# A change to a kernel

A Trainium2 kernel in Tile for eight cores. Each change is traced through the code before it is run; then its result is given, and at the end why.

## The reference

~~~python
import jax, jax.numpy as jnp
from jax import lax
import numpy as np
D_MODEL = 2048
BATCH = 1
SEQ = 512
DEPTH = 1
CHUNK = 64
MIX_WIDTH = D_MODEL
POOL_WIDTH = MIX_WIDTH // 2
POOL_WINDOWS = (2, 4, 8, 16)
POOL_GROUP = POOL_WIDTH // len(POOL_WINDOWS)
HGRN_WIDTH = MIX_WIDTH - POOL_WIDTH
HGRN_HEAD_DIM = 128
HGRN_HEADS = HGRN_WIDTH // HGRN_HEAD_DIM
IN_WIDTH = POOL_WIDTH + 4 * HGRN_WIDTH
D_FF = 4 * D_MODEL
EPS = 1e-6
kernel_name = "hybrid_pool_hgrn2_sandwich_block"
def rmsnorm(x, w):
    xf = x.astype(jnp.float32)
    r = xf * lax.rsqrt(jnp.mean(xf * xf, axis=-1, keepdims=True) + EPS)
    return (r * w.astype(jnp.float32)).astype(x.dtype)
def pool_mixer(u, pool_w, pool_b, pool_scale):
    B, S, _ = u.shape
    uf = u.astype(jnp.float32)
    c = jnp.cumsum(uf, axis=1)
    pos = jnp.arange(S)
    outs = []
    for j, w in enumerate(POOL_WINDOWS):
        sl = slice(j * POOL_GROUP, (j + 1) * POOL_GROUP)
        cj = c[..., sl]
        shifted = jnp.pad(cj, ((0, 0), (w, 0), (0, 0)))[:, :S]
        cnt = jnp.minimum(pos + 1, w).astype(jnp.float32)[None, :, None]
        dj = ((cj - shifted) / cnt - uf[..., sl]).astype(u.dtype)
        outs.append(dj @ pool_w[j] + pool_b[j])
    return jnp.concatenate(outs, axis=-1) * pool_scale
def hgrn2_chunk_scan(q, k, v, logf):
    B, S, H, Dk = q.shape
    Dv = v.shape[-1]
    N = S // CHUNK
    def to_chunks(a):
        return a.reshape(B, N, CHUNK, H, a.shape[-1]).transpose(1, 0, 3, 2, 4)
    causal = jnp.tril(jnp.ones((CHUNK, CHUNK), dtype=bool))[None, None, :, :, None]
    def step(state, inp):
        q_c, k_c, v_c, g_c = inp
        b = jnp.cumsum(g_c, axis=2)
        o_inter = jnp.einsum('bhtd,bhde->bhte', q_c * jnp.exp(b), state)
        diff = b[:, :, :, None, :] - b[:, :, None, :, :]
        decay = jnp.exp(jnp.where(causal, diff, -jnp.inf))
        scores = jnp.einsum('bhtd,bhsd,bhtsd->bhts', q_c, k_c, decay)
        o_intra = jnp.einsum('bhts,bhse->bhte', scores, v_c)
        b_last = b[:, :, -1:, :]
        new_state = jnp.exp(b_last[:, :, 0, :])[..., None] * state + jnp.einsum(
            'bhsd,bhse->bhde', k_c * jnp.exp(b_last - b), v_c)
        return new_state, o_inter + o_intra
    init = jnp.zeros((B, H, Dk, Dv), jnp.float32)
    _, o = lax.scan(step, init, (to_chunks(q), to_chunks(k), to_chunks(v), to_chunks(logf)))
    return o.transpose(1, 0, 3, 2, 4).reshape(B, S, H, Dv)
def hgrn2_mixer(q, f_pre, i, g, lb, norm_w):
    B, S, _ = q.shape
    shp = (B, S, HGRN_HEADS, HGRN_HEAD_DIM)
    qf = q.astype(jnp.float32).reshape(shp)
    vf = i.astype(jnp.float32).reshape(shp)
    sig = jax.nn.sigmoid(f_pre.astype(jnp.float32)).reshape(shp)
    lbh = lb.reshape(HGRN_HEADS, HGRN_HEAD_DIM)
    f = lbh + (1.0 - lbh) * sig
    k = (1.0 - lbh) * (1.0 - sig)
    o = hgrn2_chunk_scan(qf, k, vf, jnp.log(f))
    o = o * jax.nn.sigmoid(g.astype(jnp.float32)).reshape(shp)
    o = o * lax.rsqrt(jnp.mean(o * o, axis=-1, keepdims=True) + EPS)
    o = o * norm_w.astype(jnp.float32).reshape(HGRN_HEADS, HGRN_HEAD_DIM)
    return o.reshape(B, S, HGRN_WIDTH).astype(q.dtype)
def setup_float32(seed: int = 0) -> dict:
    key = jax.random.key(0)
    ks = jax.random.split(key, 16)
    f32 = jnp.float32
    nrm = lambda k, s, sc: jax.random.normal(k, s, f32) * sc
    gain = lambda k, s: 1.0 + 0.05 * jax.random.normal(k, s, f32)
    return {
        "x": jax.random.normal(ks[0], (BATCH, SEQ, D_MODEL), f32),
        "w_in": nrm(ks[1], (DEPTH, D_MODEL, IN_WIDTH), D_MODEL ** -0.5),
        "pool_w": nrm(ks[2], (DEPTH, len(POOL_WINDOWS), POOL_GROUP, POOL_GROUP), POOL_GROUP ** -0.5),
        "pool_b": nrm(ks[3], (DEPTH, len(POOL_WINDOWS), POOL_GROUP), 0.02),
        "pool_scale": gain(ks[4], (DEPTH, POOL_WIDTH)),
        "lb_logits": nrm(ks[5], (DEPTH + 1, HGRN_WIDTH), 0.5),
        "hgrn_norm_w": gain(ks[6], (DEPTH, HGRN_WIDTH)),
        "w_out": nrm(ks[7], (DEPTH, MIX_WIDTH, D_MODEL), MIX_WIDTH ** -0.5),
        "norm_mix_pre": gain(ks[8], (DEPTH, D_MODEL)),
        "norm_mix_post": gain(ks[9], (DEPTH, D_MODEL)),
        "norm_mlp_pre": gain(ks[10], (DEPTH, D_MODEL)),
        "norm_mlp_post": gain(ks[11], (DEPTH, D_MODEL)),
        "w_mlp_in": nrm(ks[12], (DEPTH, D_MODEL, D_FF), D_MODEL ** -0.5),
        "w_mlp_out": nrm(ks[13], (DEPTH, D_FF, D_MODEL), D_FF ** -0.5),
    }
def reference_float32(x, w_in, pool_w, pool_b, pool_scale, lb_logits, hgrn_norm_w, w_out,
              norm_mix_pre, norm_mix_post, norm_mlp_pre, norm_mlp_post,
              w_mlp_in, w_mlp_out):
    lb_all = jnp.cumsum(jax.nn.softmax(lb_logits.astype(jnp.float32), axis=0), axis=0)
    P, H4 = POOL_WIDTH, HGRN_WIDTH
    for l in range(DEPTH):
        h = rmsnorm(x, norm_mix_pre[l])
        proj = h @ w_in[l]
        u_pool = proj[..., :P]
        q = proj[..., P:P + H4]
        f_pre = proj[..., P + H4:P + 2 * H4]
        i = proj[..., P + 2 * H4:P + 3 * H4]
        g = proj[..., P + 3 * H4:P + 4 * H4]
        y_pool = pool_mixer(u_pool, pool_w[l], pool_b[l], pool_scale[l])
        y_hgrn = hgrn2_mixer(q, f_pre, i, g, lb_all[l], hgrn_norm_w[l])
        mix = jnp.concatenate([y_pool, y_hgrn], axis=-1) @ w_out[l]
        x = x + rmsnorm(mix, norm_mix_post[l])
        h = rmsnorm(x, norm_mlp_pre[l])
        ff = jnp.square(jax.nn.relu(h @ w_mlp_in[l])) @ w_mlp_out[l]
        x = x + rmsnorm(ff, norm_mlp_post[l])
    return x
_drawn_inputs = setup_float32
def setup_float32(seed=0):
    import zlib
    import numpy as np
    out = dict(_drawn_inputs(seed))
    spreads = {}
    factors = {'pool_b': 5.34}
    for name, (base, spread) in spreads.items():
        noise = np.random.default_rng([zlib.crc32(name.encode()), seed]).standard_normal(out[name].shape)
        drawn = base * np.exp(spread * noise) if base else spread * noise
        out[name] = __import__('jax').numpy.asarray(drawn.astype(out[name].dtype))
    for name, factor in factors.items():
        out[name] = (out[name] * factor).astype(out[name].dtype)
    return out
def setup_inputs():
    return {k: jnp.asarray(v).astype(jnp.bfloat16) for k, v in setup_float32(0).items()}
def reference(**inputs):
    out = reference_float32(**{k: v.astype(jnp.float32) for k, v in inputs.items()})
    return jax.tree.map(lambda v: v.astype(jnp.bfloat16), out)
~~~

## The kernel

This version passes the check below. Parts that the changes do not touch are left out, as marked.

~~~python
import numpy as np
import ml_dtypes
import concourse.bass as bass
from concourse import mybir
ALL = ("core_a", "core_b", "hbm")
GROUPS = [list(range(8))]
BF = mybir.dt.bfloat16
F32 = mybir.dt.float32
ACT = mybir.ActivationFunctionType
ALU = mybir.AluOpType
EPS = 1e-6
LN_EXP_SET = 6
def input_shard_spec():
    return {
        "x": (None, ALL, None),
        "pool_w": (None, ("core_a", "core_b"), None, "hbm"),
        "pool_b": (None, ("core_a", "core_b"), "hbm"),
        "pool_scale": (None, ALL),
        "lb_logits": (None, ALL),
        "hgrn_norm_w": (None, ALL),
        "w_out": (None, None, ALL),
        "norm_mix_post": (None, ALL),
        "norm_mlp_pre": (None, ALL),
        "norm_mlp_post": (None, ALL),
        "w_mlp_in": (None, None, ALL),
        "w_mlp_out": (None, None, ALL),
    }
def _tables():
    i = np.arange(128)
    bands = []
    for core in range(8):
        w = 2 ** (core // 2 + 1)
        d = i[None, :] - i[:, None]
        diag = ((d >= 0) & (d < w)) / w - (d == 0)
        prev = (d + 128 < w) / w
        cnt = np.minimum(i + 1, w)[None, :]
        first = ((d >= 0) & (d < w)) / cnt - (d == 0)
        bands.append(np.concatenate([diag, prev, first], axis=1))
    to = lambda a: np.asarray(a, dtype=np.float32).astype(ml_dtypes.bfloat16)
    return to(np.stack(bands))
def kernel(tc, ins, outs):
    nc = tc.nc
    v, s, g, pe = nc.vector, nc.scalar, nc.gpsimd, nc.tensor
    out = outs[0]
    band_np = _tables()
    band_d = nc.inline_tensor(band_np, name="band_table")
    pid = nc.partition_id()
    ET = mybir.EngineType
    with (
        tc.sbuf_pool(name="keep", bufs=1) as keep,
        tc.psum_pool(name="acc", bufs=5) as pacc,
        tc.psum_pool(name="pss", bufs=3) as pss,
    ):
        xrow = keep.tile([64, 2048], BF, name="xrow", tag="xrow")
        nc.scalar.dma_start(out=xrow[:], in_=ins["x"][0])
        vt0 = keep.tile([18, 128], BF, name="vt0")
        nc.scalar.dma_start(out=vt0[0:16], in_=ins["norm_mix_pre"][0].rearrange("(k p) -> k p", p=128))
        nc.scalar.add_instruction(
            mybir.InstLoadActFuncSet(name=nc.get_next_instruction_name(), act_func_set_id=LN_EXP_SET, ins=[], outs=[])
        )
        nc.scalar.dma_start(out=vt0[16:18], in_=ins["lb_logits"][:, :])
        ident_t = keep.tile([128, 128], BF, name="ident")
        ident = ident_t[:]
        g.memset(ident, 1.0)
        g.affine_select(
            out=ident, in_=ident, pattern=[[-1, 128]], compare_op=ALU.is_equal, fill=0.0, base=0, channel_multiplier=1
        )
        cons = keep.tile([128, 128], BF, name="cons")
        scr = keep.tile([1, 64], BF, name="scr")
        gates = [0]
        def gate(ap):
            n = gates[0]
            gates[0] += 1
            nc.sync.dma_start(out=scr[0:1, 4 * n : 4 * n + 4], in_=ap)
        win = keep.tile([128, 16, 640], BF, name="win", tag="win")
        wv = ins["w_in"][0].rearrange("(k p) (s c) -> p k s c", p=128, s=5)
        my = bass.ds(pid * 128, 128)
        F_, Q_, G_, U_, I_ = 0, 128, 256, 384, 512
        SEC = {F_: 2, Q_: 1, G_: 4, U_: 0, I_: 3}
        def load_win(dst, c):
            ks = slice(4 * c, 4 * c + 4)
            nc.sync.dma_start(out=win[:, ks, dst : dst + 128], in_=wv[:, ks, SEC[dst], my])
        xw = keep.tile([128, 16, 512], BF, name="xw")
        xtr = keep.tile([128, 8, 2, 64], BF, name="xtr")
        rrow = keep.tile([1, 2, 8, 64], BF, name="rrow")
        ra = [keep.tile([128, 2, 8, 256], BF, name=f"ra{h}") for h in range(2)]
        zr = [keep.tile([128, 2, 8, 256], BF, name=f"zr{h}") for h in range(2)]
        st = [keep.tile([8, 256], BF, name=f"st{h}") for h in range(2)]
        xst = [keep.tile([128, 8, 2], F32, name=f"xst{h}") for h in range(2)]
        fst = [keep.tile([128, 8, 2 if i == 3 else 1], F32, name=f"fst{i}") for i in range(4)]
        x2all = keep.tile([128, 8, 256], BF, name="x2all")
        fresh = [keep.tile([128, 8, 2, 256], BF, name=f"fresh{i}") for i in range(4)]
        xwf = xw[:].rearrange("p a b -> p (a b)")
        pair = lambda ap: ap.rearrange("p (r n t) -> p r n t", r=8, n=2)
        raf = [t[:].rearrange("p a b c -> p (a b c)") for t in ra]
        ffr = [
            [pair(raf[0]), pair(xwf[:, 0:4096]), pair(xwf[:, 4096:8192]), fresh[0][:]],
            [pair(raf[1]), fresh[1][:], fresh[2][:], fresh[3][:]],
        ]
        rd = [fresh[h][:].rearrange("p r n t -> p (r n t)")[:, 0:2048].rearrange("p (r t) -> p r t", r=8) for h in range(2)]
        fin = [zr[i // 2][:, i % 2] for i in range(4)]
        ident32 = keep.tile([128, 128], F32, name="ident32")
        v.tensor_copy(out=ident32[:], in_=ident)
        one8 = keep.tile([8, 128], BF, name="one8")
        v.memset(one8[:], 1.0)
        mean8 = keep.tile([8, 128], BF, name="mean8")
        v.memset(mean8[:], 1.0 / 2048)
        eps_t = keep.tile([128, 1], F32, name="eps_t")
        v.memset(eps_t[:], EPS)
        def rsqrt(o, i, scale):
            s.activation(o, i, ACT.Ln, bias=eps_t[0 : i.shape[0]], scale=scale)
            s.activation(o, o, ACT.Exp, scale=-0.5)
        with tc.collective(
            replica_groups=GROUPS,
            shared_outs=[t[:] for t in (xw, xtr, rrow, *ra, *zr, x2all, *st, *xst, *fst, *fresh)],
            sems=34,
        ) as cc, tc.manual_schedule(engines={ET.PE, ET.Activation, ET.DVE, ET.Pool, ET.SP}):
            sems = list(cc.sems)
            def send(dst, src, pat, kind="repeat"):
                sem = sems.pop(0)
                inc = cc.remote_dma_broadcast_einops(dst, src, remote_sem=sem, **{kind: pat})
                cc.wait_inc(sem, inc, acquire=[dst])
            with tc.sbuf_pool(name="hg", bufs=1) as hg:
                T = lambda n, dt=F32, shape=(128, 512), **k: hg.tile(list(shape), dt, name=n, **k)
                for c in range(4):
                    load_win(F_, c)
                k128 = T("k128", BF, (128, 4, 128))
                q128 = T("q128", BF, (128, 4, 128))
                k64 = T("k64", BF, (128, 4, 256))
                one = keep.tile([128, 1], BF, name="one")
                g.memset(one[:], 1.0)
                avg_t = keep.tile([128, 128], BF, name="avg_t")
                g.memset(avg_t[:], 1.0 / 128)
                avg = avg_t[:]
                for t in (k128, q128, k64):
                    g.memset(t[:], 0.0)
                g.memset(cons[:], 1.0)
                g.affine_select(
                    out=cons[:], in_=cons[:], pattern=[[1, 128]], compare_op=ALU.is_ge, fill=0.0, base=0, channel_multiplier=-1
                )
                g.affine_select(
                    out=cons[:], in_=cons[:], pattern=[[-16, 8], [0, 16]], compare_op=ALU.is_ge, fill=0.0, base=0,
                    channel_multiplier=1,
                )
                rr = T("rr", F32, (64, 1))
                junk = T("junk", BF, (64, 2048), tag="k32")
                s.activation(junk[:], xrow[:], ACT.Square, accum_out=rr[:])
                rsqrt(rr[:], rr[:], 1.0 / 2048)
                xtl = keep.tile([128, 16, 64], BF, name="xtl", tag="xtl")
                xraw = keep.tile([128, 16, 64], BF, name="xraw", tag="xraw")
                praw = pss.tile([128, 16, 64], BF, name="praw", tag="ps")
                pv0 = pss.tile([128, 18], BF, name="pv0", tag="ps")
                for k in range(16):
                    pe.transpose(praw[:, k, :], xrow[:, 128 * k : 128 * k + 128], ident[0:64, 0:64])
                    if k == 3:
                        pe.transpose(pv0[:], vt0[:], ident[0:18, 0:18])
                wpre = keep.tile([128, 18], F32, name="wpre")
                v.tensor_copy(out=wpre[:], in_=pv0[:])
                def gather_x(ks):
                    send(
                        xw[:, ks, :].rearrange("p k (r t) -> p k r t", r=8), xtl[:, ks, :], "R p k t -> S p k R t",
                    )
                XP = (slice(0, 4), slice(4, 9), slice(9, 14), slice(14, 16))
                for ks in XP:
                    v.tensor_tensor(
                        out=xtl[:, ks, :], in0=praw[:, ks, :],
                        in1=wpre[:, ks].unsqueeze(2).to_broadcast([128, ks.stop - ks.start, 64]), op=ALU.mult,
                    )
                    if ks in XP[:2]:
                        gather_x(ks)
                warm = pacc.tile([128, 512], F32, name="warm", tag="acc")
                def warm_up(n):
                    for _ in range(n):
                        pe.matmul(warm[:], k128[:, 0, :], k128[:].rearrange("p a b -> p (a b)"), start=True, stop=True)
                warm_up(3)
                prow = pss.tile([1, 64], F32, name="prow", tag="ps")
                pe.transpose(prow[:], rr[:], ident32[0:64, 0:64])
                rhl = keep.tile([1, 2, 64], BF, name="rhl")
                warm_up(4)
                v.tensor_copy(out=rhl[:, 0, :], in_=prow[:])
                v.tensor_tensor(out=rhl[:, 1, :], in0=prow[:], in1=rhl[:, 0, :], op=ALU.subtract)
                send(rrow[:], rhl[:], "R p n t -> S p n R t")
                gather_x(XP[2])
                gather_x(XP[3])
                for c in range(4):
                    s.copy(out=xraw[:, 4 * c : 4 * c + 4, :], in_=praw[:, 4 * c : 4 * c + 4, :])
                vt = keep.tile([7, 128], BF, name="vt")
                row = 0
                voff = {}
                for name, src, n in (
                    ("hnw", ins["hgrn_norm_w"][0], 1),
                    ("pb", ins["pool_b"].rearrange("a g c -> (a g c)"), 1),
                    ("ps", ins["pool_scale"][0], 1),
                    ("wpost", ins["norm_mix_post"][0], 2),
                    ("wmpre", ins["norm_mlp_pre"][0], 2),
                ):
                    nc.sync.dma_start(out=vt[row : row + n], in_=src.rearrange("(k p) -> k p", p=128))
                    voff[name] = slice(row, row + n)
                    row += n
                gate(rhl[0:1, 1, 0:4])
                for half in range(2):
                    nc.sync.dma_start(
                        out=win[:, 2 * half : 2 * half + 2, Q_ : Q_ + 128], in_=wv[:, 2 * half : 2 * half + 2, SEC[Q_], my]
                    )
                for c in range(1, 4):
                    load_win(Q_, c)
                for c in range(4):
                    load_win(U_, c)
                band = keep.tile([128, 384], BF, name="band")
                nc.sync.dma_start(out=band[:], in_=band_d[bass.ds(pid, 1)].rearrange("o p f -> (o p) f"))
                for c in range(4):
                    load_win(G_, c)
                pw = keep.tile([128, 2, 128], BF, name="pw")
                nc.sync.dma_start(out=pw[:], in_=ins["pool_w"][0, 0].rearrange("(a p) c -> p a c", p=128))
                mask = cons[:]
                for c in range(4):
                    load_win(I_, c)
                wo = keep.tile([128, 16, 256], BF, name="wo")
                wov = ins["w_out"][0].rearrange("(k p) c -> p k c", p=128)
                def load_wo(c):
                    nc.sync.dma_start(out=wo[:, 8 * c : 8 * c + 8], in_=wov[:, 8 * c : 8 * c + 8])
                k32 = T("k32", BF, (128, 4, 512), tag="k32")
                v.memset(k32[:], 0.0)
                lbl = T("lbl", F32, (128, 8))
                v.tensor_tensor(out=lbl[:, 2:3], in0=wpre[:, 16:17], in1=wpre[:, 17:18], op=ALU.max)
                v.tensor_scalar(out=lbl[:, 0:2], in0=wpre[:, 16:18], scalar1=lbl[:, 2:3], scalar2=None, op0=ALU.subtract)
                s.activation(lbl[:, 3:5], lbl[:, 0:2], ACT.Exp)
                v.tensor_tensor(out=lbl[:, 5:6], in0=lbl[:, 3:4], in1=lbl[:, 4:5], op=ALU.add)
                s.activation(lbl[:, 6:7], lbl[:, 5:6], ACT.Ln)
                lb = T("lb_", F32, (128, 1))
                v.reciprocal(out=lb[:], in_=lbl[:, 5:6])
                v.tensor_tensor(out=lb[:], in0=lb[:], in1=lbl[:, 3:4], op=ALU.mult)
                v.tensor_tensor(out=lbl[:, 7:8], in0=lbl[:, 1:2], in1=lbl[:, 6:7], op=ALU.subtract)
                ln1mlb = lbl[:, 7:8]
                def project(dst, hooks={}):
                    p = pacc.tile([128, 512], F32, name=f"p{dst}", tag="acc")
                    for k in range(16):
                        pe.matmul(p[:], win[:, k, dst : dst + 128], xw[:, k, :], start=k == 0, stop=k == 15)
                        if k in hooks:
                            hooks[k]()
                    return p
                R = T("R")
                rc = keep.tile([128, 4], F32, name="rc")
                def row_factors():
                    rps = pacc.tile([128, 512], F32, name="rps", tag="acc")
                    flat = rrow[:].rearrange("p n r t -> p n (r t)")
                    for n in range(2):
                        pe.matmul(rps[:], one8[0:1, :], flat[:, n, :], start=n == 0, stop=n == 1)
                    s.copy(out=R[:], in_=rps[:])
                def column_factors():
                    rcp = pss.tile([128, 4], F32, name="rcp", tag="ps")
                    flat = rrow[:].rearrange("p n r t -> p n (r t)")
                    for i in range(4):
                        for n in range(2):
                            pe.matmul(rcp[:, i : i + 1], flat[:, n, 128 * i : 128 * i + 128], one8[0:1, 0:1], start=n == 0, stop=n == 1)
                    s.copy(out=rc[:], in_=rcp[:])
                pf = project(F_, {8: lambda: (row_factors(), column_factors())})
                zf = T("zf", tag="zf")
                e = T("e", tag="e")
# ... lines 260 to 263 left out
                kk = T("kk", BF)
                halves = [slice(0, 256), slice(256, 512)]
                for hs in halves:
                    v.tensor_tensor(out=zf[:, hs], in0=pf[:, hs], in1=R[:, hs], op=ALU.mult)
                for hs in halves:
                    v.tensor_scalar(out=zf[:, hs], in0=zf[:, hs], scalar1=-80.0, scalar2=None, op0=ALU.max)
                for hs in halves:
                    s.activation(e[:, hs], zf[:, hs], ACT.Exp, scale=-1.0)
                for hs in halves:
                    s.activation(l1[:, hs], e[:, hs], ACT.Ln, bias=1.0)
                    s.activation(l0[:, hs], e[:, hs], ACT.Ln, bias=1.0, scale=lb[:])
                    g.tensor_tensor(out=kt[:, hs], in0=zf[:, hs], in1=l1[:, hs], op=ALU.add)
                    v.tensor_tensor(out=l0[:, hs], in0=l0[:, hs], in1=l1[:, hs], op=ALU.subtract)
                    v.tensor_tensor_scan(
                        out=b[:, hs], data0=one[:, 0:1].to_broadcast([128, 256]), data1=l0[:, hs],
                        initial=b[:, 255:256] if hs.start else 0.0, op0=ALU.mult, op1=ALU.add,
                    )
                for hs in halves:
                    s.activation(kk[:, hs], kt[:, hs], ACT.Exp, bias=ln1mlb, scale=-1.0)
                nm = T("nm", F32, (128, 4))
                v.tensor_scalar(out=nm[:], in0=b[:, 127:512:128], scalar1=-1.0, scalar2=None, op0=ALU.mult)
                pq = project(Q_)
                sg = T("sg", tag="e")
                zg = T("zg", tag="zf")
                pg = [None, None]
                def gate_mm(h, ks=range(16)):
                    if 0 in ks:
                        pg[h] = pacc.tile([128, 256], F32, name="pg", tag="acc")
                    for k in ks:
                        pe.matmul(
                            pg[h][:], win[:, k, G_ : G_ + 128], xw[:, k, 256 * h : 256 * h + 256],
                            start=k == 0, stop=k == 15,
                        )
                def gate_in(h):
                    hs = slice(256 * h, 256 * h + 256)
                    v.tensor_tensor(out=zg[:, hs], in0=pg[h][:], in1=R[:, hs], op=ALU.mult)
                    v.tensor_scalar(out=zg[:, hs], in0=zg[:, hs], scalar1=-80.0, scalar2=None, op0=ALU.max)
                def sigmoid(h):
                    hs = slice(256 * h, 256 * h + 256)
                    s.activation(sg[:, hs], zg[:, hs], ACT.Exp, scale=-1.0)
                    s.activation(sg[:, hs], sg[:, hs], ACT.Ln, bias=1.0)
                    s.activation(sg[:, hs], sg[:, hs], ACT.Exp, scale=-1.0)
# ... lines 306 to 308 left out
                def project_nat(h, sec, cs_=range(4)):
                    if 0 in cs_:
                        ui[h, sec] = pacc.tile([128, 2, 128], F32, name="ui", tag="acc")
                    for c in cs_:
                        for k in range(4 * c, 4 * c + 4):
                            for j in range(2):
                                t0 = 256 * h + 128 * j
                                pe.matmul(
                                    ui[h, sec][:, j, :], xw[:, k, t0 : t0 + 128], win[:, k, sec : sec + 128],
                                    start=k == 0 and j == 0, stop=k == 15, skip_group_check=True,
                                )
                def scale_nat(h, sec, eng):
                    dst = uv[:, int(sec == I_), 2 * h : 2 * h + 2, :]
                    if eng is v:
                        v.tensor_tensor(
                            out=dst, in0=ui[h, sec][:],
                            in1=rc[:, 2 * h : 2 * h + 2].unsqueeze(2).to_broadcast([128, 2, 128]), op=ALU.mult,
                        )
                    else:
                        for j in range(2):
                            s.mul(out=dst[:, j, :], in_=ui[h, sec][:, j, :], mul=rc[:, 2 * h + j : 2 * h + j + 1])
                project_nat(0, U_)
                gate_mm(0, range(0, 7))
                og, sq, ds_, rn, ys, pn, po, pd, pps = ([None, None] for _ in range(9))
                def pool(h):
                    pd[h] = pss.tile([128, 256], F32, name="pd", tag="ps")
                    for j in range(2):
                        t = 2 * h + j
                        o = pd[h][:, 128 * j : 128 * j + 128]
                        pe.matmul(o, un[:, t, :], band[:, 0:128] if t else band[:, 256:384], start=True, stop=t == 0)
                        if t:
                            pe.matmul(o, un[:, t - 1, :], band[:, 128:256], start=False, stop=True)
                    ds_[h] = T("ds_", BF, (128, 256), bufs=2)
                    if h:
                        v.tensor_copy(out=ds_[h][:], in_=pd[h][:])
                    else:
                        s.copy(out=ds_[h][:], in_=pd[h][:])
                    if h:
                        send_pool(h)
                def send_pool(h):
                    send(rd[h], ds_[h][:], "R p t -> S p R t")
                def pool_mix(h):
                    pp = pss.tile([128, 256], F32, name="pp", tag="ps")
                    for a in range(2):
                        pe.matmul(pp[:], pw[:, a, :], rd[h][:, bass.ds(pid // 2 * 2 + a, 1), :], start=a == 0, stop=a == 1)
                    pps[h] = T("pps", BF, (128, 256), bufs=2)
                    v.tensor_scalar(out=pps[h][:], in0=pp[:], scalar1=pbias, scalar2=pscale, op0=ALU.add, op1=ALU.mult)
                    send(ra[h][:, 0], pps[h][:], "R p t -> S p R t")
                dd, ex, ql = {}, {}, {}
                def diff(L):
                    n, c = 512 // L, (7 if L == 16 else L // 2 - 1)
                    bv = b[:].rearrange("p (n l) -> p n l", l=L)
                    dd[L] = T(f"d{L}", F32, (128, n, L), tag="d16" if L == 16 else "dl", bufs=1 if L == 16 else 2)
                    (g if L == 16 else v).tensor_tensor(out=dd[L][:], in0=bv, in1=bv[:, :, c : c + 1].to_broadcast([128, n, L]), op=ALU.subtract)
                def exps(L):
                    n, hl, d = 512 // L, L // 2, dd[L]
                    ex[L] = T(f"ex{L}", BF, (128, n, L), tag="ex", bufs=3)
                    s.activation(ex[L][:, :, 0:hl], d[:, :, 0:hl], ACT.Exp, scale=-1.0)
                    s.activation(ex[L][:, :, hl:L], d[:, :, hl:L], ACT.Exp)
                def keys(L):
# ... lines 369 to 373 left out
                    per = 128 // L
                    kz = (k64 if L == 64 else k32)[:].rearrange("p t (a b) -> p t a b", b=L)
                    kz = kz[:, :, 0 : per * per : per + 1, 0:hl]
                    g.tensor_tensor(
# ... lines 378 to 382 left out
                def queries(L):
                    n, hl = 512 // L, L // 2
                    qv = q[:].rearrange("p (n l) -> p n l", l=L)[:, :, hl:L]
                    if L == 128:
                        v.tensor_tensor(out=q128[:, :, 64:128], in0=qv, in1=ex[L][:, :, hl:L], op=ALU.mult)
                        return
                    ql[L] = T(f"ql{L}", BF, (128, n, hl))
                    v.tensor_tensor(out=ql[L][:], in0=qv, in1=ex[L][:, :, hl:L], op=ALU.mult)
# ... lines 391 to 427 left out
                def far_exps(h):
                    o, c_ = 256 * h, slice(256 + 128 * h, 384 + 128 * h)
                    s.activation(ek[:, c_], b[:, o : o + 128], ACT.Exp, bias=b[:, o + 127 : o + 128], scale=-1.0)
                    s.activation(eq[:, c_], b[:, o + 128 : o + 256], ACT.Exp, bias=nm[:, 2 * h : 2 * h + 1])
                def far(h):
                    o, c_ = 256 * h, slice(256 + 128 * h, 384 + 128 * h)
                    g.tensor_tensor(out=k256[:, h, :], in0=kk[:, o : o + 128], in1=ek[:, c_], op=ALU.mult)
                    v.tensor_tensor(out=q256[:, h, :], in0=q[:, o + 128 : o + 256], in1=eq[:, c_], op=ALU.mult)
                def far_half():
                    s.activation(ek[:, 0:256], b[:, 0:256], ACT.Exp, bias=b[:, 255:256], scale=-1.0)
                    s.activation(eq[:, 0:256], b[:, 256:512], ACT.Exp, bias=nm[:, 1:2])
                    g.tensor_tensor(out=k512[:], in0=kk[:, 0:256], in1=ek[:, 0:256], op=ALU.mult)
                    v.tensor_tensor(out=q512[:], in0=q[:, 256:512], in1=eq[:, 0:256], op=ALU.mult)
                far_exps(0)
                far(0)
                pv = pss.tile([128, 32], BF, name="pv", tag="ps")
                pe.transpose(pv[:, 0:7], vt[:], ident[0:7, 0:7])
                vc = keep.tile([128, 7], F32, name="vc")
                v.tensor_copy(out=vc[:], in_=pv[:, 0:7])
                hnw, pbias, pscale, wpost, wmpre = (
                    vc[:, voff[n]] for n in ("hnw", "pb", "ps", "wpost", "wmpre")
                )
                sc = pacc.tile([128, 4, 128], F32, name="sc", tag="acc")
                sb = pacc.tile([128, 4, 128], F32, name="sb", tag="acc")
                for t in range(4):
                    pe.matmul(sc[:, t, :], k128[:, t, :], q128[:, t, :], start=True, stop=False)
                    for a in range(2):
                        pe.matmul(
                            sc[:, t, 64 * a + 32 : 64 * a + 64], k64[:, t, 128 * a : 128 * a + 128],
                            ql[64][:, 2 * t + a, :], start=False, stop=False,
                        )
                    for a in range(4):
                        pe.matmul(
                            sc[:, t, 32 * a + 16 : 32 * a + 32], k32[:, t, 128 * a : 128 * a + 128],
                            ql[32][:, 4 * t + a, :], start=False, stop=a == 3,
# ... lines 463 to 467 left out
                for t in range(4):
                    pe.matmul(sb[:, t, :], kb[:, 128 * t : 128 * t + 128], qb[:, 128 * t : 128 * t + 128], start=True, stop=True)
                sbs = T("sbs", BF, (128, 4, 128))
                v.tensor_tensor(out=sbs[:], in0=sb[:], in1=mask.unsqueeze(1).to_broadcast([128, 4, 128]), op=ALU.mult)
                s2s = T("s2s", BF, (128, 2, 128))
                def far_scores(h):
                    s2 = pss.tile([128, 128], F32, name="s2", tag="ps")
                    pe.matmul(s2[:], k256[:, h, :], q256[:, h, :], start=True, stop=True)
                    if h:
                        v.tensor_copy(out=s2s[:, h, :], in_=s2[:])
                    else:
                        s.copy(out=s2s[:, h, :], in_=s2[:])
                far_scores(0)
                project_nat(0, I_, (2, 3))
# ... lines 482 to 486 left out
                w12 = keep.tile([128, 2], F32, name="w12")
                g.tensor_tensor(out=w12[:], in0=wpost, in1=wmpre, op=ALU.mult)
                far_exps(1)
                PIECES = [(slice(0, 128), slice(128, 256)), (slice(0, 256),)]
                def attend(h):
                    po[h] = pss.tile([128, 256], F32, name="po", tag="ps")
                    for j in range(2):
# ... lines 494 to 500 left out
                        for n, (l, r) in enumerate(terms):
                            pe.matmul(o, l, r, start=n == 0, stop=n == len(terms) - 1)
                    og[h] = T("og", F32, (128, 256), bufs=2)
                    v.tensor_tensor(out=og[h][:], in0=po[h][:], in1=sg[:, 256 * h : 256 * h + 256], op=ALU.mult)
                    sq[h] = T("sq", BF, (128, 256), bufs=2)
                    s.activation(sq[h][:], og[h][:], ACT.Square)
                def norm(h):
                    pn[h] = pss.tile([128, 256], F32, name="pn", tag="ps")
                    pe.matmul(pn[h][:], avg, sq[h][:], start=True, stop=True)
                    rn[h] = T("rn", F32, (128, 256), bufs=2)
                    rsqrt(rn[h][:], pn[h][:], 1.0)
                    ys[h] = T("ys", BF, (128, 256), bufs=2)
                    for t_ in PIECES[h]:
                        v.scalar_tensor_tensor(out=ys[h][:, t_], in0=og[h][:, t_], scalar=hnw, in1=rn[h][:, t_], op0=ALU.mult, op1=ALU.mult)
                        send(ra[h][:, 1, :, t_], ys[h][:, t_], "R p t -> S p R t")
                w1v = ins["w_mlp_in"][0].rearrange("(r m p) c -> p m r c", p=128, m=2)
                w1a = keep.tile([128, 2, 8, 512], BF, name="w1a", tag="w1a")
                w1b = keep.tile([128, 2, 8, 512], BF, name="w1b", tag="win")
                def load_w1(gr, pieces):
                    for i in pieces:
                        m, r = i // 4, i % 4
                        nc.sync.dma_start(
                            out=(w1a, w1b)[gr][:, m, 2 * r : 2 * r + 2],
                            in_=w1v[:, m, 2 * r : 2 * r + 2, 512 * gr : 512 * gr + 512],
                        )
# ... lines 526 to 529 left out
                send(
                    xtr[:], xraw[:].rearrange("p (s m) t -> p s m t", s=8),
                    "R p (S o) m t -> S p (R o) m t", kind="rearrange",
                )
# ... lines 534 to 537 left out
                def far_half_scores():
                    cp = pacc.tile([128, 2, 256], F32, name="cp", tag="acc")
                    for t in range(2):
                        pe.matmul(cp[:, t, :], k512[:, 128 * t : 128 * t + 128], q512[:], start=True, stop=True)
                    v.tensor_copy(out=cs[:], in_=cp[:])
                cs = T("cs", BF, (128, 2, 256))
                xw2 = {}
                xw2_t = keep.tile([128, 2, 2, 256], F32, name="xw2_t", tag="xrow")
                def scaled_x(h):
                    xw2[h] = xw2_t[:, h]
                    for m in range(2):
                        g.tensor_scalar(
                            out=xw2[h][:, m, :].rearrange("p (r t) -> p r t", r=4), in0=xtr[:, 4 * h : 4 * h + 4, m, :],
                            scalar1=wmpre[:, m : m + 1], scalar2=None, op0=ALU.mult,
                        )
                scaled_x(0)
                pm, sqm, sts = {}, {}, {}
                def outproj(h, src, parts, first=False, last=False):
                    if first:
                        pm[h] = [pacc.tile([128, 256], F32, name=f"pm{i}", tag="acc") for i in range(2)]
                        sqm[h] = keep.tile([128, 2, 256], BF, name="sqm")
                    for i, t_ in parts:
                        for k in range(8):
                            pe.matmul(
                                pm[h][i][:, t_], wo[:, 8 * src + k, 128 * i : 128 * i + 128], ra[h][:, src, k, t_],
                                start=first and k == 0, stop=last and k == 7, skip_group_check=True,
                            )
                    if last:
                        s.activation(sqm[h][:, i, :], pm[h][i][:], ACT.Square)
                full = slice(0, 256)
                def stat(h):
                    pst = pss.tile([1, 256], F32, name="pst", tag="ps")
                    for m in range(2):
                        pe.matmul(pst[:], one[:, 0:1], sqm[h][:, m, :], start=m == 0, stop=m == 1)
                    sts[h] = keep.tile([1, 256], BF, name="sts")
                    v.tensor_copy(out=sts[h][:], in_=pst[:])
                    send(st[h][:], sts[h][:], "R p t -> S (R p) t")
# ... lines 575 to 584 left out
                tt_t = keep.tile([128, 2, 2, 256], F32, name="tt_t", tag="tt")
                def residual(h):
                    pr = pss.tile([128, 256], F32, name="pr", tag="ps")
                    pe.matmul(pr[:], mean8[:], st[h][:], start=True, stop=True)
                    r1 = keep.tile([128, 256], F32, name="r1")
                    rsqrt(r1[:], pr[:], 1.0)
                    x2t[h] = keep.tile([128, 4, 256], BF, name=f"x2t{h}", tag="xraw" if h else "xtl")
                    zs[h] = keep.tile([128, 2, 256], BF, name="zs", tag="zs")
                    tt[h] = tt_t[:, h]
                    for m in range(2):
                        ts_ = PIECES[h] if m == 0 else PIECES[1]
                        for t_ in ts_:
                            v.tensor_tensor(out=tt[h][:, m, t_], in0=pm[h][m][:, t_], in1=r1[:, t_], op=ALU.mult)
# ... lines 598 to 603 left out
                def skip(h):
                    for m in range(2):
                        v.scalar_tensor_tensor(
                            out=x2t[h][:, m, :].rearrange("p (r t) -> p r t", r=4),
                            in0=tt[h][:, m, :].rearrange("p (r t) -> p r t", r=4), scalar=wpost[:, m : m + 1],
                            in1=xtr[:, 4 * h : 4 * h + 4, m, :], op0=ALU.mult, op1=ALU.add,
                        )
# ... lines 611 to 625 left out
                def mlp1_mm(h, gr, hooks={}):
                    ps = [(pss if (h, gr, i) == (0, 1, 1) else pacc).tile([128, 2, 256], F32, name=f"m1_{i}", tag="ps" if (h, gr, i) == (0, 1, 1) else "acc") for i in range(2)]
                    w = (w1a, w1b)[gr]
                    for m in range(2):
                        for t_ in PIECES[1 if gr or m else h]:
                            for r in range(8):
                                for n in range(4):
                                    pe.matmul(
                                        ps[n // 2][:, n % 2, t_], w[:, m, r, 128 * n : 128 * n + 128], zr[h][:, m, r, t_],
                                        start=m == 0 and r == 0 and n % 2 == 0 and t_.start == 0, stop=m == 1 and r == 7,
                                        skip_group_check=True,
                                    )
                                kx = 8 * m + r
                                if kx in hooks and t_.stop == 256:
                                    hooks[kx]()
                    return ps
                def norm1():
                    norm(1)
                    skip(0)
                def pool1():
                    pool_mix(1)
                    gate(ys[1][0:1, 0:4])
                    load_w1(1, range(8))
                def mix1():
                    for m in range(2):
                        outproj(1, 0, [(m, full)], last=True)
                m1_00 = mlp1_mm(0, 0, {
                    2: norm1, 8: pool1, 13: lambda: outproj(1, 1, [(0, full), (1, full)], first=True),
                    14: mix1, 15: lambda: stat(1),
                })
            with tc.sbuf_pool(name="late", bufs=1) as late:
                L_ = lambda n, dt=F32, shape=(128, 256), **k: late.tile(list(shape), dt, name=n, **k)
                w2v = ins["w_mlp_out"][0].rearrange("(r n p) c -> p r n c", p=128, r=8)
                w2a = L_("w2a", BF, (128, 4, 8, 256))
                w2b = keep.tile([128, 4, 8, 256], BF, name="w2b", tag="w1a")
# ... lines 661 to 665 left out
                def rows_a(h):
                    ss[h] = L_("ss", F32, (128, 2), bufs=2)
                    for j in range(2):
                        px = pss.tile([128, 256], BF, name="px", tag="ps")
                        for m in range(2):
                            pe.transpose(px[:, 128 * m : 128 * m + 128], x2t[h][:, m, 128 * j : 128 * j + 128], ident)
                        v.tensor_copy(out=x2[:, 2 * h + j, :], in_=px[:])
                        jk = L_("jk", BF, (128, 256), bufs=2)
# ... lines 674 to 679 left out
                def rows_b(h):
                    sl = slice(2 * h, 2 * h + 2)
                    sm = L_("sm", F32, (128, 2), bufs=2)
                    v.tensor_reduce(out=sm[:], in_=xst[h][:].rearrange("p r f -> p f r"), axis=mybir.AxisListType.X, op=ALU.add)
                    v.tensor_scalar(out=sm[:], in0=sm[:], scalar1=1.0 / 2048, scalar2=EPS, op0=ALU.mult, op1=ALU.add)
                    v.reciprocal(out=a2[:, sl], in_=sm[:])
                    v.tensor_scalar(out=a2s[:, sl], in0=a2[:, sl], scalar1=2048.0**-0.5, scalar2=None, op0=ALU.mult)
                fs, ffs = {}, {}
                def mlp1_out(h, gr, ps):
                    for i in range(2):
                        rl_ = L_("relu", BF, (128, 2, 256), bufs=2)
                        s.activation(rl_[:], ps[i][:], ACT.Relu)
                        fs[h, gr, i] = L_("fs", BF, (128, 2, 256), bufs=2)
                        v.tensor_tensor(out=fs[h, gr, i][:], in0=rl_[:], in1=rl_[:], op=ALU.mult)
# ... lines 694 to 700 left out
                def mlp1(h, gr, hooks={}):
                    mlp1_out(h, gr, mlp1_mm(h, gr, hooks))
                mlp1_out(0, 0, m1_00)
                def res1():
                    residual(1)
                    skip(1)
                    gate(zs[1][0:1, 1, 0:4])
                mlp1(0, 1, {5: res1, 8: lambda: rows_a(0)})
                nc.sync.dma_start(out=rw_mlp[:], in_=ins["norm_mlp_post"][:, :].to_broadcast([128, 256]))
                gate(fs[0, 0, 1][0:1, 0, 0:4])
                for r in range(4):
                    nc.sync.dma_start(out=w2a[:, r], in_=w2v[:, :, r, :])
                rows_b(0)
                mlp1(1, 0, {3: lambda: rows_a(1)})
# ... lines 715 to 718 left out
                def write_out(i, r0, r1, queue):
                    queue.dma_start(
                        out=out[0, 128 * i : 128 * i + 128, 256 * r0 : 256 * r1].rearrange("p (r c) -> p r c", c=256),
                        in_=fin[i][:, r0:r1],
                    )
                def mlp2_mm(i, cols):
                    h, j = i // 2, i % 2
                    p2 = pacc.tile([128, 256], F32, name="p2", tag="acc")[:, cols]
                    for n in range(8):
                        for r in range(8):
                            pe.matmul(
                                p2, ffr[h][n // 2][:, r, n % 2, 128 * j : 128 * j + 128],
                                (w2a if n < 4 else w2b)[:, n % 4, r, cols],
                                start=n == 0 and r == 0, stop=n == 7 and r == 7,
                            )
                    return p2
                def square_sum(i, p2, acc):
                    jk = L_("jk", BF, (128, 256), bufs=2)
                    s.activation(jk[:, 0 : p2.shape[1]], p2, ACT.Square, scale=a2s[:, i : i + 1], accum_out=acc)
                def factor(i):
                    co = L_("co", F32, (128, 1), bufs=2)
                    v.tensor_reduce(out=co[:], in_=fst[i][:].rearrange("p r f -> p (r f)"), axis=mybir.AxisListType.X, op=ALU.add)
                    rsqrt(co[:], co[:], 1.0)
                    return co
# ... lines 743 to 780 left out
~~~

## The check

Each version is built for the chip and then run in the instruction-level simulator with its race detector on. The run must end, and the outputs must be finite and agree with the reference within bounds. A version can fail by a data race, a semaphore race, a deadlock, NaN or inf, wrong values, a read of memory that it has not written, or a refusal by the build. The simulator fills memory that was never written with NaN and refuses most reads of bytes that still belong to an earlier tile. Tile gives a tile its slot at its first write; tiles of one tag take their slots in the order in which the code first writes them, while other ready work may be reordered; a deadlock over slots is found when the kernel is built.

## Change 1, to the kernel above

~~~diff
--- before.py
+++ after.py
@@ -53,12 +53,12 @@
     ):
         xrow = keep.tile([64, 2048], BF, name="xrow", tag="xrow")
         nc.scalar.dma_start(out=xrow[:], in_=ins["x"][0])
-        vt0 = keep.tile([18, 128], BF, name="vt0")
-        nc.scalar.dma_start(out=vt0[0:16], in_=ins["norm_mix_pre"][0].rearrange("(k p) -> k p", p=128))
+        vt0 = keep.tile([16, 128], BF, name="vt0")
+        nc.scalar.dma_start(out=vt0[:], in_=ins["norm_mix_pre"][0].rearrange("(k p) -> k p", p=128))
         nc.scalar.add_instruction(
             mybir.InstLoadActFuncSet(name=nc.get_next_instruction_name(), act_func_set_id=LN_EXP_SET, ins=[], outs=[])
         )
-        nc.scalar.dma_start(out=vt0[16:18], in_=ins["lb_logits"][:, :])
+        lb2 = keep.tile([2, 128], BF, name="lb2")
         ident_t = keep.tile([128, 128], BF, name="ident")
         ident = ident_t[:]
         g.memset(ident, 1.0)
@@ -124,6 +124,7 @@
                 T = lambda n, dt=F32, shape=(128, 512), **k: hg.tile(list(shape), dt, name=n, **k)
                 for c in range(4):
                     load_win(F_, c)
+                nc.sync.dma_start(out=lb2[:], in_=ins["lb_logits"][:, :])
                 k128 = T("k128", BF, (128, 4, 128))
                 q128 = T("q128", BF, (128, 4, 128))
                 k64 = T("k64", BF, (128, 4, 256))
@@ -148,13 +149,14 @@
                 rsqrt(rr[:], rr[:], 1.0 / 2048)
                 xtl = keep.tile([128, 16, 64], BF, name="xtl", tag="xtl")
                 xraw = keep.tile([128, 16, 64], BF, name="xraw", tag="xraw")
-                praw = pss.tile([128, 16, 64], BF, name="praw", tag="ps")
-                pv0 = pss.tile([128, 18], BF, name="pv0", tag="ps")
+                prs = [pss.tile([128, n, 64], BF, name="praw", tag="ps") for n in (4, 12)]
+                praw = lambda ks: prs[0][:, ks] if ks.stop <= 4 else prs[1][:, ks.start - 4 : ks.stop - 4]
+                pv0 = pss.tile([128, 16], BF, name="pv0", tag="ps")
                 for k in range(16):
-                    pe.transpose(praw[:, k, :], xrow[:, 128 * k : 128 * k + 128], ident[0:64, 0:64])
+                    pe.transpose(praw(slice(k, k + 1))[:, 0], xrow[:, 128 * k : 128 * k + 128], ident[0:64, 0:64])
                     if k == 3:
-                        pe.transpose(pv0[:], vt0[:], ident[0:18, 0:18])
-                wpre = keep.tile([128, 18], F32, name="wpre")
+                        pe.transpose(pv0[:], vt0[:], ident[0:16, 0:16])
+                wpre = keep.tile([128, 16], F32, name="wpre")
                 v.tensor_copy(out=wpre[:], in_=pv0[:])
                 def gather_x(ks):
                     send(
@@ -163,7 +165,7 @@
                 XP = (slice(0, 4), slice(4, 9), slice(9, 14), slice(14, 16))
                 for ks in XP:
                     v.tensor_tensor(
-                        out=xtl[:, ks, :], in0=praw[:, ks, :],
+                        out=xtl[:, ks, :], in0=praw(ks),
                         in1=wpre[:, ks].unsqueeze(2).to_broadcast([128, ks.stop - ks.start, 64]), op=ALU.mult,
                     )
                     if ks in XP[:2]:
@@ -177,13 +179,16 @@
                 pe.transpose(prow[:], rr[:], ident32[0:64, 0:64])
                 rhl = keep.tile([1, 2, 64], BF, name="rhl")
                 warm_up(4)
+                plb = pss.tile([128, 2], BF, name="plb", tag="ps")
+                pe.transpose(plb[:], lb2[:], ident[0:2, 0:2])
+                lbv = T("lbv", F32, (128, 2))
                 v.tensor_copy(out=rhl[:, 0, :], in_=prow[:])
                 v.tensor_tensor(out=rhl[:, 1, :], in0=prow[:], in1=rhl[:, 0, :], op=ALU.subtract)
                 send(rrow[:], rhl[:], "R p n t -> S p n R t")
                 gather_x(XP[2])
                 gather_x(XP[3])
                 for c in range(4):
-                    s.copy(out=xraw[:, 4 * c : 4 * c + 4, :], in_=praw[:, 4 * c : 4 * c + 4, :])
+                    s.copy(out=xraw[:, 4 * c : 4 * c + 4, :], in_=praw(slice(4 * c, 4 * c + 4)))
                 vt = keep.tile([7, 128], BF, name="vt")
                 row = 0
                 voff = {}
@@ -222,8 +227,9 @@
                 k32 = T("k32", BF, (128, 4, 512), tag="k32")
                 v.memset(k32[:], 0.0)
                 lbl = T("lbl", F32, (128, 8))
-                v.tensor_tensor(out=lbl[:, 2:3], in0=wpre[:, 16:17], in1=wpre[:, 17:18], op=ALU.max)
-                v.tensor_scalar(out=lbl[:, 0:2], in0=wpre[:, 16:18], scalar1=lbl[:, 2:3], scalar2=None, op0=ALU.subtract)
+                v.tensor_copy(out=lbv[:], in_=plb[:])
+                v.tensor_tensor(out=lbl[:, 2:3], in0=lbv[:, 0:1], in1=lbv[:, 1:2], op=ALU.max)
+                v.tensor_scalar(out=lbl[:, 0:2], in0=lbv[:], scalar1=lbl[:, 2:3], scalar2=None, op0=ALU.subtract)
                 s.activation(lbl[:, 3:5], lbl[:, 0:2], ACT.Exp)
                 v.tensor_tensor(out=lbl[:, 5:6], in0=lbl[:, 3:4], in1=lbl[:, 4:5], op=ALU.add)
                 s.activation(lbl[:, 6:7], lbl[:, 5:6], ACT.Ln)
~~~

### Trace

1. Hunks, in order.
 - Hunk 1: `vt0` shrinks from 18 to 16 rows, filled by one ACT-queue DMA. The ACT-queue load of `lb_logits` goes, and a new `keep` tile `lb2` [2,128] BF is declared.
 - Hunk 2: `lb2` is loaded from the SP queue, after the four `load_win(F_, c)`.
 - Hunk 3: `praw` becomes two PSUM tiles of tag "ps" (4 and 12 blocks) behind a lambda. `pv0` and `wpre` go from 18 to 16 columns.
 - Hunk 4: the scaling loop reads `praw(ks)`.
 - Hunk 5: a new "ps" tile `plb` [128,2], a PE transpose into it, and a new `hg` tile `lbv`. The `xraw` copies use the lambda.
 - Hunk 6: `lbv` is copied from `plb` on DVE, and `lbl` is computed from `lbv`.

2. Hunk 1: is `vt0` fully written before its read? `vt0[:]` receives `norm_mix_pre[0]` as "(k p) -> k p" with p=128, which is 2048/128 = 16 rows, so [16,128] matches. `pe.transpose(pv0[:], vt0[:], ident[0:16, 0:16])` reads 16 rows and yields [128,16], which equals the new `pv0` and `wpre`. The removed DMA took with it only the wait of the `pv0` transpose on rows 16:18, and those rows no longer exist.

3. Does anything still use `wpre` columns 16 or 17? The printed users are `wpre[:, ks]` with `ks.stop` at most 16, and the two `lbl` lines, which now use `lbv`. None remains in the printed lines.

4. Hunk 2: who writes `lb2`, and with what shape? `lb_logits` is (2, 1024) sharded over eight cores on its last axis, so [2,128] per core. `lb2[:]` is [2,128], starting at partition 0. The only reader is `pe.transpose(plb[:], lb2[:], ident[0:2, 0:2])`, later in the code, and Tile puts that transpose behind the DMA's completion. On SP only the four weight loads into `win` precede it, and none of them waits for PE work. The load is plain with no cast, so an SP issue is legal.

5. Hunk 3, indices by hand.
 - k=0: stop 1, `prs[0][:, 0:1][:, 0]`, which is [128,64].
 - k=3: stop 4, still `prs[0]`, block 3. Then `pv0` is transposed.
 - k=4: stop 5, `prs[1][:, 0:1]`.
 - k=15: stop 16, `prs[1][:, 11:12]`, the last of 12 blocks.
 - XP: (0,4) gives `prs[0]` 0:4. (4,9) gives `prs[1]` 0:5, (9,14) gives 5:10 and (14,16) gives 10:12. None crosses the split.
 - `xraw` copies: c=0 reads `prs[0]` 0:4. c=1 to 3 read `prs[1]` at 0:4, 4:8 and 8:12.
 Every block read was written, and each read shape equals its output's shape.

6. PSUM size: `prs[0]` is 4·64·2 = 512 bytes and `prs[1]` is 12·64·2 = 1536 bytes, each within one 2 KiB bank. The tag already holds a [128,2,256] F32 tile of 2048 bytes, so the slot size is unchanged. Pools remain at 5 + 3 = 8 banks.

7. Are the bf16 transposes well formed? The Trainium skill's PSUM page says a 2-byte transpose writes pairs as 4-byte words, so an odd count or a stepped output goes wrong. The counts are 64, 16 and 2, all even with unit step, at byte offsets 128·k, 0 and 0. A transpose also clears the bits of its bank, but no accumulation group is open in these "ps" banks then; the `warm` group sits in `pacc`.

8. Does the split create a bank conflict? DVE can read `prs[0]` while PE writes `prs[1]`, but two live tiles occupy different banks. DVE scaling and ACT copying both touch `prs[1]`, two readers of one bank. They belong to one tile, and Tile orders same-bank accesses of two engines within a tensor.

9. Slots of tag "ps", three of them. First writes in code order are `prs[0]` (k=0), `pv0` (after k=3), `prs[1]` (k=4), `prow`, `plb`, `rcp`. The first three fill slots 0, 1 and 2.
 - `prow` needs one release. `pv0` is freed by `v.tensor_copy(out=wpre[:], in_=pv0[:])`, which needs only the transpose after k=3. If slot 0 were taken instead, it is freed by the XP[0] multiply and the c=0 copy, neither of which needs `prow`.

10. `plb` is the tight one: where in the code do its candidate slots come free? `prow` is released by the two `rhl` operations on DVE, and `prs[0]` by `s.copy` with c=0 on ACT. Both are written after the `plb` transpose. Could this be a circular wait? PE stands at `plb`.
 - DVE ahead of `rhl` holds the `wpre` copy and four multiplies. They read `praw` and `pv0`, both produced before `plb` on PE, and `wpre`, which DVE's own copy writes. DVE can therefore finish `rhl` without `plb`.
 - ACT ahead of the c=0 copy holds `Square` and the `rsqrt` pair, needing `xrow` and `eps_t` only.
 - The DVE read of `plb`, `v.tensor_copy(out=lbv[:], in_=plb[:])`, comes after `rhl`, so DVE does not block on `plb` before it frees `prow`.
 The manual schedule names each engine separately, and a release on another engine need not stand earlier in the text. No cycle exists; PE merely stalls.

11. `rcp` is next, inside `project(F_)` at k=8. At that point `prow`, `prs[0]` and `prs[1]` are freed by DVE and ACT work that waits for no later PE instruction. `plb` itself is freed by the `lbv` copy, which comes before the `zf` multiplies that wait for `pf`. In front of the `lbv` copy on DVE stands `v.memset(k32[:], 0.0)`, which needs the `junk` slot; that is freed after `Square`. No loop closes there either.

12. Could PE's stall on `lb2` hang anything? The transpose waits for the fifth SP DMA, and nothing ahead of it on SP depends on PE. `project(F_)` needs the earlier four loads anyway. The `gate` and later SP loads follow in program order.

13. Hunk 6 legality: `lbv` [128,2] F32 in SBUF is written from a bf16 PSUM read on DVE, as `wpre` is written from `pv0`. `lbv[:, 0:1]` and `lbv[:, 1:2]` are SBUF inputs starting in one quadrant. `scalar1=lbl[:, 2:3]` is written just before. The values are those formerly in `wpre[:, 16:18]`: row 0 of `lb_logits` to column 0 and row 1 to column 1. `lb` and `ln1mlb` keep their meaning.

14. Space: `lb2` adds 256 bytes per partition, `lbv` a few tens, and `wpre` shrinks by 8 bytes. The growth is under half a KiB, and the total cannot be formed with tiles left out.

15. Semaphores and sends: the order of `gather_x`, the `rrow` send and the later sends is unchanged, so `sems.pop(0)` yields the same assignment. No send pattern changed shape, and `gates` is untouched.

16. Weighing: no read lacks a writer, no index leaves its tile, and no bank is shared anew. The riskiest new access is the `plb` transpose, whose slot is freed only by instructions written later in the code. The line that closes it is `v.tensor_tensor(out=rhl[:, 1, :], in0=prow[:], ...)`, which depends on nothing after `prow` on PE, together with the c=0 `s.copy`. What remains is a small risk of a slot deadlock at the build or of a space refusal. The forecast is a pass.

Verdict before the run: it passes the check (chance of passing: 86 in 100).

### Result

The version passed the check.

## Why change 1 passed

A near version produced NaN or inf:

~~~text
concourse.bass_interp.WorkerFailure: Worker process crashed during simulation: 1 (exit code 1), 2 (exit code 1), 3 (exit code 1), 5 (exit code 1), 6 (exit code 1), 7 (exit code 1)
Worker 1 raised bass_rust.NonfiniteError: plb_223 has 256 nan elements, 100%
(The other workers' errors are in this exception's `raised`, and on stderr.)
~~~

From that version to this one:

~~~diff
--- before.py
+++ after.py
@@ -125,4 +125,5 @@
                 for c in range(4):
                     load_win(F_, c)
+                nc.sync.dma_start(out=lb2[:], in_=ins["lb_logits"][:, :])
                 k128 = T("k128", BF, (128, 4, 128))
                 q128 = T("q128", BF, (128, 4, 128))
@@ -202,5 +203,4 @@
                     voff[name] = slice(row, row + n)
                     row += n
-                nc.sync.dma_start(out=lb2[:], in_=ins["lb_logits"][:, :])
                 gate(rhl[0:1, 1, 0:4])
                 for half in range(2):
~~~

The rule comes from the language: Tile takes dependencies from the order in which the code issues accesses, so a read waits only for writes issued before it. `lb2` has one writer, `nc.sync.dma_start(out=lb2[:], in_=ins["lb_logits"][:, :])`, and one printed reader, `pe.transpose(plb[:], lb2[:], ident[0:2, 0:2])`. In this version the load stands directly after the four `load_win(F_, c)`, ahead of the transpose, which therefore waits for that DMA.

The near version put the same load after the `vt` loads, just before `gate(rhl[0:1, 1, 0:4])`. That is behind the transpose in the code, so no write precedes the read. The transpose took the NaN with which the simulator fills unwritten memory. The message shows it: `plb_223 has 256 nan elements, 100%`, and `plb` is [128,2], which is 256 elements. The printed hunks differ only in the place of that load, so the cause is pinned.

The other new risk is the "ps" slot of `plb`. `prow` is freed by the two `rhl` operations on DVE, and neither they nor the work in front of them needs anything that PE does after `prow`. What the near version would do on a chip was not run; with no order behind the load, the transpose would likely read stale bytes.

The trace in hindsight. The forecast was right. Step 4 decided it: it named the single writer and reader of `lb2` and noted that the reader stands "later in the code"; the near run shows that this order is what matters. Step 16 instead ranked the slot of `plb` as riskiest; the pass settles that doubt, steps 10 to 12, and the space risk of step 14.

Two numbers are false. Step 7 gives "at byte offsets 128·k, 0 and 0". That holds only for k below 4; in `prs[1]` the offset is 128·(k−4), from 0 to 1408 bytes, inside its 1536. The conclusion stands, since every offset is a multiple of 4. Step 14 mixes two counts: unpadded, `lbv` adds 8 bytes per partition and not "a few tens"; padded to 32 bytes, it adds 32 and `wpre` shrinks by 32, not 8. Its bound of half a KiB holds either way. No step rested on left-out lines.

To carry over. When a tile filled by a DMA gets a new or moved load, check that the load stands before the tile's first reader in the code, since Tile orders a read only behind writes already issued.
